# A change to a kernel

A Trainium2 kernel in Tile for eight cores. Each change is traced through the code before it is run; then its result is given, and at the end why.

## The inputs

From the reference program:

~~~python
D_MODEL = 2048
BATCH = 1
SEQ = 256
DEPTH = 1
MIX_WIDTH = D_MODEL
ATTN_WIDTH = MIX_WIDTH // 2
SSM_WIDTH = MIX_WIDTH - ATTN_WIDTH
HEAD_DIM = 128
N_HEADS = ATTN_WIDTH // HEAD_DIM
DILATED_PATTERNS = ((128, 1), (512, 4), (2048, 16))
N_BUCKETS = 32
MAX_DISTANCE = 2048
SSM_GROUP = 16
N_SSM_GROUPS = SSM_WIDTH // SSM_GROUP
SSM_STATE = 64
D_FF = 5632
EPS = 1e-6
DT_MIN = 0.001
DT_MAX = 0.1
NEG_INF = -1e30
kernel_name = 'hybrid_dilated_attn_s5_macaron'
~~~

The reference program's inputs, by name, type and shape, before any split over the cores:

~~~text
x: bfloat16 [1, 256, 2048]
ffn1_norm: bfloat16 [1, 2048]
ffn1_w_gate: bfloat16 [1, 2048, 5632]
ffn1_w_up: bfloat16 [1, 2048, 5632]
ffn1_w_down: bfloat16 [1, 5632, 2048]
mix_norm: bfloat16 [1, 2048]
w_in: bfloat16 [1, 2048, 4096]
q_norm: bfloat16 [1, 128]
k_norm: bfloat16 [1, 128]
rel_bias: bfloat16 [32, 8]
ssm_lambda_re: bfloat16 [1, 64, 64]
ssm_lambda_im: bfloat16 [1, 64, 64]
ssm_log_dt: bfloat16 [1, 64]
ssm_b_re: bfloat16 [1, 64, 64, 16]
ssm_b_im: bfloat16 [1, 64, 64, 16]
ssm_c_re: bfloat16 [1, 64, 16, 64]
ssm_c_im: bfloat16 [1, 64, 16, 64]
ssm_d: bfloat16 [1, 1024]
glu_w: bfloat16 [1, 1024, 1024]
glu_b: bfloat16 [1, 1024]
w_out: bfloat16 [1, 2048, 2048]
ffn2_norm: bfloat16 [1, 2048]
ffn2_w_gate: bfloat16 [1, 2048, 5632]
ffn2_w_up: bfloat16 [1, 2048, 5632]
ffn2_w_down: bfloat16 [1, 5632, 2048]
~~~

## The kernel

This version passes the check below. Parts that the changes do not touch are left out, as marked.

~~~python
import math
from contextlib import ExitStack
import numpy as np
import concourse.bass as bass
from concourse import mybir
from concourse.masks import make_identity
BF = mybir.dt.bfloat16
F32 = mybir.dt.float32
F16 = mybir.dt.float16
ACT = mybir.ActivationFunctionType
OP = mybir.AluOpType
AX = mybir.AxisListType
GROUPS = [list(range(8))]
EPS = 1e-6
P = 128
def input_shard_spec():
    a = ("core_a", "core_b", "hbm")
    col = (None, None, a)
    spec = {n: col for n in (
        "ffn1_w_gate", "ffn1_w_up", "ffn1_w_down",
        "ffn2_w_gate", "ffn2_w_up", "ffn2_w_down", "glu_w", "w_out")}
    for n in ("mix_norm", "ffn2_norm", "rel_bias", "ssm_d", "glu_b", "ssm_log_dt"):
# ... lines 23 to 28 left out
def _bias_rows():
    d = 255 - np.arange(384)
    dist = np.maximum(d, 0)
    df = np.maximum(dist, 16).astype(np.float32)
    large = 16 + (np.log(df / np.float32(16)) / np.float32(math.log(2048 / 16)) * np.float32(16)).astype(np.int32)
    bucket = np.where(dist < 16, dist, np.minimum(large, 31))
    cnt = (dist <= 128).astype(np.int32) + (dist % 4 == 0) + (dist % 16 == 0)
# ... lines 36 to 43 left out
def kernel(tc, ins, outs):
    nc = tc.nc
    out = outs[0]
    with ExitStack() as es:
        cst = es.enter_context(tc.sbuf_pool(name="cst", bufs=1))
        wp = es.enter_context(tc.sbuf_pool(name="wp", bufs=1))
        ap_ = es.enter_context(tc.sbuf_pool(name="act", bufs=1))
        tmp = es.enter_context(tc.sbuf_pool(name="tmp", bufs=2))
        ps = es.enter_context(tc.psum_pool(name="ps", bufs=6))
        pss = es.enter_context(tc.psum_pool(name="pss", bufs=2))
        dr = es.enter_context(tc.tile_pool(name="dr", bufs=1, space=bass.MemoryType.DRAM))
        def big():
            return ps.tile([P, 512], F32, name="big")
        def sml(shape=(P, 512), dt=F32):
            return pss.tile(list(shape), dt, name="sml")
        pid = nc.sync.partition_id()
        pid_g = nc.gpsimd.partition_id()
        su = tc.sbuf_pool(name="setup", bufs=1)
        sup = su.__enter__()
        wq = []
        def sync_dep(i, on, why):
            tc.add_manual_dep(i.ins, on.ins.name,
                              mybir.DependencyInfo(mybir.DependencyClass.Sync, mybir.DependencyReason.DATA), reason=why)
        gate = []
        def wdma(dst, src, depth=4):
            i = nc.sync.dma_start(dst, src)
            if len(wq) >= depth:
                sync_dep(i, wq[-depth], "load pacing")
            for g in gate:
                sync_dep(i, g, "load order")
            gate.clear()
            wq.append(i)
            return i
        order = es.enter_context(tc.manual_schedule(engines={
            mybir.EngineType.PE, mybir.EngineType.DVE, mybir.EngineType.Activation, mybir.EngineType.Pool,
            mybir.EngineType.SP}))
        xn = ap_.tile([P, 2, 2048], BF, name="xn")
        for h in range(2):
            for t in range(2):
                nc.sync.dma_start(xn[:, t, h * 1024:(h + 1) * 1024],
                                  ins["x"][0, t * P:(t + 1) * P, h * 1024:(h + 1) * 1024])
        sm1 = sup.tile([16, P], BF, name="sm1")
        sm = sup.tile([16, P], BF, name="sm")
        ldr = sup.tile([4, 2], BF, name="ldr")
        braw = sup.tile([P, 2, 4, 16], BF, name="braw")
        craw = sup.tile([P, 2, 64], BF, name="craw")
        par = (np.arange(P)[:, None] // 16) % 2 == (np.arange(P)[None, :] // 64)
        steps = np.concatenate([np.arange(1, 5), 4 * np.arange(1, 65)])
        consts = np.concatenate([np.tile(steps[None], (P, 1)), par], 1).astype(np.float32)
        cns_d = nc.inline_tensor((consts.view(np.uint32) >> 16).astype(np.uint16), name="cnst")
        cns = sup.tile([P, 196], BF, name="cns")
        rows_d = nc.inline_tensor(_bias_rows(), name="biasrows")
        rows = sup.tile([35, 384], BF, name="rows")
        relb = sup.tile([32, 1], BF, name="relb")
        warm = cst.tile([P, 1], F32, name="warm")
        mhalf = cst.tile([P, 8], F32, name="mhalf")
        nc.gpsimd.memset(mhalf[:], -0.5)
        def table(f):
            nc.scalar.activation(warm[:], mhalf[:, 0:1], f)
        table(ACT.Exp)
        nc.scalar.dma_start(sm1[:], ins["ffn1_norm"][0].rearrange("(k p) -> k p", p=P))
        nc.scalar.dma_start(sm[8:12, :], ins["ssm_lambda_re"][0].rearrange("(i g) p -> i (g p)", g=2))
        nc.scalar.dma_start(sm[12:16, :], ins["ssm_lambda_im"][0].rearrange("(i g) p -> i (g p)", g=2))
        nc.scalar.dma_start(ldr[:], ins["ssm_log_dt"][0].rearrange("(i g) -> i g", g=2))
        idf = cst.tile([P, P], F32, name="idf")
        make_identity(nc, idf[:])
        nc.gpsimd.dma_start(sm[0:2, :], ins["mix_norm"][0].rearrange("(k p) -> k p", p=P))
        nc.gpsimd.dma_start(sm[2:4, :], ins["ffn2_norm"][0].rearrange("(k p) -> k p", p=P))
        nc.gpsimd.dma_start(sm[4:5, :], ins["q_norm"][0:1, :])
        nc.gpsimd.dma_start(sm[5:6, :], ins["k_norm"][0:1, :])
        nc.gpsimd.dma_start(sm[6:7, :], ins["ssm_d"][0:1, :])
        nc.gpsimd.dma_start(sm[7:8, :], ins["glu_b"][0:1, :])
        nc.gpsimd.dma_start(cns[:].bitcast(mybir.dt.uint16), cns_d[:])
        wgu1 = wp.tile([P, 16, 2, 704], BF, name="wgu")
        for (c0, c1, ks) in ((0, 384, (0, 2, 4, 8, 12, 16)), (384, 704, (0, 4, 8, 12, 16))):
            for k0, k1 in zip(ks, ks[1:]):
                nk = k1 - k0
                for g, nm in enumerate(("ffn1_w_gate", "ffn1_w_up")):
                    wdma(wgu1[:, k0:k0 + nk, g, c0:c1],
                         ins[nm][0, k0 * P:(k0 + nk) * P, c0:c1].rearrange("(k p) f -> p k f", p=P))
            if not c0:
                for r, (bn, cn) in enumerate((("ssm_b_re", "ssm_c_re"), ("ssm_b_im", "ssm_c_im"))):
                    nc.sync.dma_start(braw[:, r], ins[bn][0].rearrange("(i g) p c -> (g p) i c", g=2))
                    nc.sync.dma_start(craw[:, r], ins[cn][0].rearrange("g c p -> (g c) p"))
                nc.sync.dma_start(rows[:].bitcast(mybir.dt.uint16), rows_d[:])
                nc.sync.dma_start(relb[:], ins["rel_bias"][:, :])
        xs = sup.tile([P, 2, 256], BF, name="xs")
        def load_down(nm):
            w = wp.tile([P, 44, 256], BF, name="wd")
            full = ins[nm][0].rearrange("(r f) d -> r f d", f=704)
            for j in range(5):
                for r in (0, 4):
                    wdma(w[:, j * 8 + r:j * 8 + r + 4, :], full[r:r + 4, j * P:(j + 1) * P, :].rearrange("r p d -> p r d"))
            tail = full[:, 640:704, :].rearrange("(i j) p d -> j p i d", j=2)
            for j in range(2):
                wdma(w[j * 64:(j + 1) * 64, 40:44, :], tail[j])
            return w
        wd1 = load_down("ffn1_w_down")
        win = wp.tile([P, 4, 16, P], BF, name="win")
        def load_in(s, hh=range(4)):
            for h in hh:
                wdma(win[:, s, h * 4:(h + 1) * 4], ins["w_in"][0, h * 512:(h + 1) * 512, bass.ds(pid * P + s * 1024, P)]
                     .rearrange("(k p) f -> p k f", p=P))
        wglu = wp.tile([P, 8, P], BF, name="wglu")
        wout = wp.tile([P, 16, 256], BF, name="wout")
        def load_out2():
            for h in range(1, 4):
                wdma(wout[:, h * 4:(h + 1) * 4],
                     ins["w_out"][0, h * 512:(h + 1) * 512, :].rearrange("(k p) f -> p k f", p=P))
        def load_out():
            wdma(wglu[:], ins["glu_w"][0].rearrange("(p k) f -> p k f", p=P))
            for h in range(1):
                wdma(wout[:, h * 4:(h + 1) * 4],
                     ins["w_out"][0, h * 512:(h + 1) * 512, :].rearrange("(k p) f -> p k f", p=P))
        idb = cst.tile([P, P], BF, name="idb")
        nc.vector.tensor_copy(idb[:], idf[:])
        idf32 = sup.tile([P, P], F32, name="idf32")
        nc.vector.tensor_scalar(idf32[:], idf[:], 32.0 * math.sqrt(2048.0), None, OP.mult)
        onesb = cst.tile([P, 1], BF, name="onesb")
        nc.vector.memset(onesb[:], 1.0)
        onesf = cst.tile([P, P], F32, name="onesf")
        nc.vector.memset(onesf[:], 1.0)
        ssq = cst.tile([P, 2, 4], F32, name="ssq")
        nc.vector.memset(ssq[:, :, 3:4], 2048.0 * EPS)
        junk = wp.tile([P, 2048], BF, name="wtail")
        def ssq_dve(t, c, a, b):
            nc.vector.scalar_tensor_tensor(junk[:, 0:b - a], xn[:, t, a:b], 1.0, xn[:, t, a:b], OP.mult, OP.mult,
                                           accum_out=ssq[:, t, c:c + 1])
        xg = ap_.tile([P, 16, 256], F16, name="xg")
        nc.vector.memset(xg[:, 0:2, :], 1.0)
        pz0 = big()
        dummy = lambda n: [nc.tensor.matmul(pz0[:], xg[:, 0, 0:P], xg[:, 0:2, :].rearrange("p a b -> p (a b)"),
                                            start=True, stop=True) for _ in range(n)]
        dummy(4)
        ssq_dve(0, 0, 0, 1024)
        g1ps = sml((P, 16), BF)
        nc.tensor.transpose(g1ps[:], sm1[:], idb[0:16, 0:16])
        g1t = cst.tile([P, 16], F32, name="g1t")
        xts = [ps.tile([P, 4, 256], BF, name="big") for _ in range(3)]
        for ks in (range(4, 8), range(8, 16)):
            for t in range(2):
                for k in ks:
                    nc.tensor.transpose(xts[k // 4 - 1][:, k % 4, t * P:(t + 1) * P], xn[:, t, k * P:(k + 1) * P], idb[:])
        dummy(4)
        def ssq_act(t, c, a, b):
            nc.scalar.activation(junk[:, a - 1024:b - 1024] if a >= 1024 else junk[:, 1024:1024 + b - a], xn[:, t, a:b],
                                 ACT.Square, accum_out=ssq[:, t, c:c + 1])
        ssq_act(1, 0, 0, 1024)
        ssq_dve(0, 1, 1024, 1632)
        ssq_act(0, 2, 1632, 2048)
        ssq_dve(1, 1, 1024, 1536)
        ssq_act(1, 2, 1536, 2048)
        nc.scalar.activation(g1t[:], g1ps[:], ACT.Copy, scale=1.0 / 32)
        def rsq(dst, src, n):
            nc.gpsimd.tensor_tensor(dst, src, mhalf[:, 0:n], OP.pow)
        def diags(cols, split=False, cols2=None):
            res = []
            for t in range(2):
                dg = tmp.tile([P, P], F32, name="dg")
                if split and t:
                    nc.scalar.activation(dg[:], idf[:], ACT.Copy, scale=cols[:, t:t + 1])
                else:
                    c2 = None if cols2 is None else cols2[:, t:t + 1]
                    nc.vector.tensor_scalar(dg[:], idf[:], cols[:, t:t + 1], c2, OP.mult, OP.bypass if c2 is None else OP.mult)
                res.append(dg)
            return res
        def bcast(cols, split=False, dgs=None):
            b = sml((P, 256))
            for t, dg in enumerate(dgs or diags(cols, split)):
                nc.tensor.matmul(b[:, t * P:(t + 1) * P], onesf[:], dg[:], start=True, stop=True)
            return b
        ldx = sup.tile([4, 2, 64], BF, name="ldx")
        nc.scalar.activation(ldx[:], ldr[:].unsqueeze(2).to_broadcast([4, 2, 64]), ACT.Copy)
        ms1 = cst.tile([P, 2], F32, name="ms1")
        nc.vector.tensor_reduce(ms1[:], ssq[:], AX.X, OP.add)
        rs1 = cst.tile([P, 2], F32, name="rs1")
        rsq(rs1[:], ms1[:], 2)
        dgn = sup.tile([P, 2, P], F16, name="dgn")
        nc.vector.tensor_scalar(dgn[:, 0], idf32[:], rs1[:, 0:1], None, OP.mult)
        nc.scalar.activation(dgn[:, 1], idf32[:], ACT.Copy, scale=rs1[:, 1:2])
        def x_pair(kp):
            pt = sml()
            for kq in range(2):
                for t in range(2):
                    nc.tensor.matmul(pt[:, kq * 256 + t * P:kq * 256 + (t + 1) * P],
                                     xn[:, t, (2 * kp + kq) * P:(2 * kp + kq + 1) * P], dgn[:, t], start=True, stop=True)
            for kq in range(2):
                k = 2 * kp + kq
                src = pt[:, kq * 256:(kq + 1) * 256]
                if kp % 2:
                    nc.scalar.activation(xg[:, k, :], src, ACT.Copy, scale=g1t[:, k:k + 1])
                else:
                    nc.vector.tensor_scalar(xg[:, k, :], src, g1t[:, k:k + 1], None, OP.mult)
        rbp = big()
        for t in range(2):
            nc.tensor.matmul(rbp[:, t * P:(t + 1) * P], xg[:, 0, 0:P], dgn[:, t], start=True, stop=True)
        x_pair(0)
        rb1 = ap_.tile([P, 256], F32, name="rb1")
        nc.scalar.activation(rb1[:], rbp[:, 0:256], ACT.Copy)
        x_pair(1)
        for k in range(4, 16):
            nc.vector.scalar_tensor_tensor(xg[:, k, :], xts[k // 4 - 1][:, k % 4, :], g1t[:, k:k + 1], rb1[:], OP.mult, OP.mult)
        em = cst.tile([P, 8, 4, 2, 16], BF, name="em")
        nc.gpsimd.memset(em[:], 0.0)
        ctb = cst.tile([P, 2, P], BF, name="ctb")
        ktz = cst.tile([P, 4, P], BF, name="ktz")
        nc.gpsimd.memset(ktz[:], 0.0)
        dgd = cst.tile([P, P], BF, name="dgd")
        ptz = cst.tile([P, 4, 8, P], BF, name="ptz")
        nc.gpsimd.memset(ptz[:], 0.0)
        xin = cst.tile([P, 2, 4, 64], BF, name="xin")
        nc.gpsimd.memset(xin[:, :, :, 0:1], 0.0)
        nc.gpsimd.tensor_copy(xs[:], xn[:, :, bass.ds(pid_g * 256, 256)])
        sbc = ap_.tile([P, 256], F32, name="sbc")
        scol = cst.tile([P, 2], F32, name="scol")
        s2n = cst.tile([P, 2], F32, name="s2n")
        s2r = cst.tile([P, 2], F32, name="s2r")
        nc.vector.tensor_scalar(sbc[:], rb1[:], 32.0, 1.0 / 512, OP.min, OP.mult)
        nc.vector.tensor_scalar(scol[:], rs1[:], 1.0 / math.sqrt(2048.0), math.sqrt(2048.0) / 16, OP.min, OP.mult)
        c4 = lambda t: t.rearrange("p (a b) -> p a b", b=64)
        scb = smt = gqk = gz = cosf = sinf = rt = bias = bias_load = skew_store = None
        def setup():
            nonlocal scb, smt, gqk, gz, cosf, sinf, rt, bias, bias_load, skew_store
            G = nc.vector
            s4 = lambda n, *sh: sup.tile([P, *sh, 4], F32, name=n)
            MAGIC = 12582912.0
            C1 = 6.28125
            C2 = 2 * math.pi - C1
            def reduce_angle(ang, r_, n_):
                G.tensor_scalar(n_[:], ang, 1.0 / (2 * math.pi), MAGIC, OP.mult, OP.add)
                G.tensor_scalar(n_[:], n_[:], MAGIC, None, OP.subtract)
                G.scalar_tensor_tensor(r_[:], n_[:], -C1, ang, OP.mult, OP.add)
                G.scalar_tensor_tensor(r_[:], n_[:], -C2, r_[:], OP.mult, OP.add)
                G.tensor_scalar(r_[:], r_[:], 3.1415925, -3.1415925, OP.min, OP.max)
            smps = sml((P, 20), BF)
            nc.tensor.transpose(smps[:, 0:16], sm[0:16, :], idb[0:16, 0:16])
            nc.tensor.transpose(smps[:, 16:20], ldx[:].rearrange("a b c -> a (b c)"), idb[0:4, 0:4])
            yield 0
            smt = cst.tile([P, 20], F32, name="smt")
            nc.vector.tensor_copy(smt[:], smps[:])
            gqk = cst.tile([P, 1], F32, name="gqk")
            nc.vector.scalar_tensor_tensor(gqk[:], smt[:, 4:5], math.sqrt(P), smt[:, 5:6], OP.mult, OP.mult)
            nc.vector.tensor_scalar(dgd[:], idb[:], smt[:, 6:7], None, OP.mult)
            lre, lim = smt[:, 8:12], smt[:, 12:16]
            dt = s4("dt")
            nc.scalar.activation(dt[:], smt[:, 16:20], ACT.Exp)
            hpi = sup.tile([P, 1], F32, name="hpi")
            nc.vector.memset(hpi[:], math.pi / 2)
            lsq = sup.tile([P, 2, 4], F32, name="lsq")
            nc.vector.tensor_tensor(lsq[:].rearrange("p a b -> p (a b)"), smt[:, 8:16], smt[:, 8:16], OP.mult)
            th, ad, rlq = s4("th"), s4("ad"), s4("rlq")
            G.tensor_tensor(th[:], lim, dt[:], OP.mult)
            G.tensor_tensor(ad[:], lre, dt[:], OP.mult)
            G.tensor_tensor(rlq[:], lsq[:, 0], lsq[:, 1], OP.add)
            thn, thr = s4("thn"), s4("thr")
            adj = sup.tile([P, 4, 4], F32, name="adj")
            bj = lambda c: c.unsqueeze(1).to_broadcast([P, 4, 4])
            G.tensor_tensor(adj[:], bj(ad[:]), cns[:, 0:4].unsqueeze(2).to_broadcast([P, 4, 4]), OP.mult)
            mag = sup.tile([P, 4, 4], F32, name="mag")
            nc.scalar.activation(mag[:], adj[:], ACT.Exp)
            reduce_angle(th[:], thr, thn)
            nc.vector.reciprocal(rlq[:], rlq[:])
            nc.vector.scalar_tensor_tensor(s2n[:], scol[:], 1.0 / 2048, scol[:], OP.mult, OP.mult)
            rsq(s2r[:], s2n[:], 2)
            ang = sup.tile([P, 4, 68], F32, name="ang")
            an = sup.tile([P, 4, 68], F32, name="an")
            ar_ = sup.tile([P, 4, 68], F32, name="ar")
# ... lines 311 to 313 left out
            si = cst.tile([P, 4, 68], F32, name="si")
            co = cst.tile([P, 4, 68], F32, name="co")
            nc.scalar.activation(si[:], ar_[:], ACT.Sin)
            G.scalar_tensor_tensor(an[:], ar_[:], -1.0, ar_[:], OP.mult, OP.max)
            nc.scalar.activation(co[:], an[:], ACT.Sin, bias=hpi[:], scale=-1.0)
            yield 10
            pw = sup.tile([P, 5, 2, 4], F32, name="pw")
# ... lines 321 to 330 left out
            G.scalar_tensor_tensor(t2[:, 1], zr[:], -1.0, lim, OP.mult, OP.mult)
            G.tensor_tensor(t1[:], t1[:], t2[:], OP.add)
            G.tensor_tensor(cf[:], t1[:], rlq[:].unsqueeze(1).to_broadcast([P, 2, 4]), OP.mult)
            pr, pi = pw[:, 0:4, 0], pw[:, 0:4, 1]
            q1, q2 = sup.tile([P, 2, 4, 4], F32, name="q1"), sup.tile([P, 2, 4, 4], F32, name="q2")
# ... lines 336 to 339 left out
            pc = sup.tile([P, 2, 4, 4], F32, name="pc")
            G.tensor_tensor(pc[:], q1[:], q2[:], OP.add)
            w4 = lambda a: a.unsqueeze(3).to_broadcast([P, 4, 4, 16])
            b4 = lambda r: braw[:, r].unsqueeze(1).to_broadcast([P, 4, 4, 16])
            e1 = sup.tile([P, 2, 4, 4, 16], F32, name="g1")
            e2 = sup.tile([P, 2, 4, 4, 16], F32, name="g2")
# ... lines 346 to 350 left out
            em5 = em[:].rearrange("p (j r) i g c -> p j r i g c", r=2)
            for r, op in ((0, OP.subtract), (1, OP.add)):
                for h in range(2):
                    sl = slice(h * 64, (h + 1) * 64)
                    G.tensor_tensor(em5[sl, :, r, :, h, :], e1[sl, r], e2[sl, r], op)
            cmk = sup.tile([P, 2, 2, 64], BF, name="cmk")
# ... lines 357 to 359 left out
            rl = sup.tile([35, P], BF, name="rl")
            nc.vector.memset(rl[32:35, :], 1.0)
            nc.vector.tensor_copy(rl[0:32, :], relb[:].to_broadcast([32, P]))
            scb = cst.tile([P, 2, 4, 64], BF, name="scb")
# ... lines 364 to 367 left out
            rt = cst.tile([P, 2, 4, 64], F32, name="rt")
# ... lines 369 to 371 left out
            yield 2
            bps = sml((P, 384))
            nc.tensor.matmul(bps[:], rl[:], rows[:], start=True, stop=True)
            skew = dr.tile([1, 384], F32, name="skew")
            parts = []
            for c0, c1 in ((0, 256), (256, 384)):
                bsb = tmp.tile([P, 256], F32, name="f1")
                nc.scalar.activation(bsb[:, 0:c1 - c0], bps[:, c0:c1], ACT.Copy)
                parts.append((c0, c1, bsb))
            bias = cst.tile([P, 256], F32, name="bias")
            skew_store = lambda: [nc.sync.dma_start(skew[0:1, c0:c1], t[0:1, 0:c1 - c0]) for c0, c1, t in parts]
            def bias_load():
                src = skew[0:1, 1:257]
                return nc.sync.dma_start(bias[:], bass.AP(src.tensor, src.offset, [[1, P], [1, 256]]))
            cps = sml((P, 2, P), BF)
            for r in range(2):
                nc.tensor.transpose(cps[:, r], cmk[:, r].rearrange("p a b -> p (a b)"), idb[:])
            ctf = sup.tile([P, 2, P], F32, name="ctf")
            nc.vector.tensor_copy(ctb[:, 0], cps[:, 0])
            nc.vector.tensor_scalar(ctb[:, 1], cps[:, 1], -1.0, None, OP.mult)
            nc.vector.tensor_copy(ctf[:], cps[:])
            gz = cst.tile([P, 4, 2, P], BF, name="gz")
            g1, g2 = sup.tile([P, 4, 4, 32], F32, name="g1"), sup.tile([P, 4, 4, 32], F32, name="g2")
            c3 = lambda r: ctf[:, r].rearrange("p (i c) -> p i c", i=4).unsqueeze(1).to_broadcast([P, 4, 4, 32])
            p3 = lambda r: pw[:, 1:5, r].unsqueeze(3).to_broadcast([P, 4, 4, 32])
            gv = gz[:].rearrange("p t r (i x) -> p t r i x", x=32)
            G.tensor_tensor(g1[:], c3(0), p3(0), OP.mult)
            G.tensor_tensor(g2[:], c3(1), p3(1), OP.mult)
            G.tensor_tensor(gv[:, :, 0], g1[:], g2[:], OP.subtract)
            yield 3
            eps_ = sml((P, 8, P), BF)
            for j in range(8):
                nc.tensor.transpose(eps_[:, j, :], em[:, j].rearrange("p i g c -> p (i g c)"), idb[:])
            for i in range(4):
                nc.vector.tensor_copy(ptz[32 * i:32 * i + 32, i], eps_[32 * i:32 * i + 32])
# ... lines 407 to 411 left out
        def hid_buffers(dt):
            return (ap_.tile([P, 8, 3, 256], dt, name="hidA"), [ap_.tile([P, 8, 256], dt, name=f"hidB{j}") for j in range(2)],
                    ap_.tile([P, 8, 256], dt, name="hidT"))
        hidA, hidB, hidT = hid_buffers(F16)
        hg = [ap_.tile([P, 8, 256], F16, name=f"hg{d}") for d in range(2)]
        st1 = ap_.tile([P, 8, 2], F32, name="st1")
        st2 = ap_.tile([P, 8, 2], F32, name="st2")
# ... lines 419 to 422 left out
        def next_collective(tiles, n):
            nonlocal cc
            coll.close()
            cc = coll.enter_context(tc.collective(replica_groups=GROUPS, shared_outs=[t[:] for t in tiles], sems=n))
            sems[:] = list(cc.sems)
        def gather(dst, src, pat="R p f -> S p R f", **kw):
            s = sems.pop(0)
            cc.remote_dma_broadcast_einops(dst, src, remote_sem=s, repeat=pat, **kw)
            cc.wait_inc(s, 16, acquire=[dst])
        def ffn_hidden(wgu, mov, korder, finish, dt, hA, hB, hT, hooks, halves=False):
            wt_ = wp.tile([P, 2048], BF, name="wtail")
            wt = wt_[:].rearrange("p (k f) -> p k f", f=P)
            pA = [big() for _ in range(3)]
            for n, k in enumerate(korder):
                for j in range(3):
                    for g in range(2):
                        nc.tensor.matmul(pA[j][:, g * 256:(g + 1) * 256], wgu[:, k, g, j * P:(j + 1) * P], mov(k),
                                         start=(n == 0 and g == 0), stop=(n == 15), skip_group_check=True)
                hooks(n)
            hA_l = ap_.tile([P, 3, 256], dt, name="hAl")
            for j in range(3):
                finish(pA[j][:, 0:256], pA[j][:, 256:512], hA_l[:, j, :])
            gather(hA[:], hA_l[:], "R p j f -> S p R j f")
            hooks(16)
            kk = list(enumerate(korder))
            pB = [big() for _ in range(2)]
            pT = big()
            def tail_copy(k0, k1):
                for g in range(2):
                    nc.vector.tensor_copy(wt[:, k0:k1, g * 64:(g + 1) * 64], wgu[:, k0:k1, g, 640:704])
            def mm_b(j, part):
                for n, k in part:
                    for g in range(2):
                        nc.tensor.matmul(pB[j][:, g * 256:(g + 1) * 256], wgu[:, k, g, (3 + j) * P:(4 + j) * P], mov(k),
                                         start=(n == 0 and g == 0), stop=(n == 15), skip_group_check=True)
            def mm_t(part):
                for n, k in part:
                    nc.tensor.matmul(pT[:, 0:256], wt[:, k, :], mov(k), start=(n == 0), stop=(n == 15), skip_group_check=True)
            def done_b(j):
                hB_l = tmp.tile([P, 256], dt, name="hBl")
                finish(pB[j][:, 0:256], pB[j][:, 256:512], hB_l[:])
                gather(hB[j][:], hB_l[:])
                hooks(17 + j)
            if halves:
                tail_copy(0, 16)
                for part in (kk[:8], kk[8:]):
                    for j in range(2):
                        mm_b(j, part)
                        if part[0][0]:
                            done_b(j)
                mm_t(kk)
            else:
                tail_copy(0, 16)
                for j in range(2):
                    mm_b(j, kk)
                    done_b(j)
                mm_t(kk)
            hT_l = tmp.tile([P, 256], dt, name="hBl")
            finish(pT[0:64, 0:256], pT[64:128, 0:256], hT_l[0:64, :], 0, 64)
            gather(hT[0:64], hT_l[0:64, :])
        def hid_tiles(hA, hB, hT):
            res = [(hA[:, r, j, :], j * 8 + r) for j in range(3) for r in range(8)]
            for j in range(2):
                res += [(hB[j][:, r, :], (3 + j) * 8 + r) for r in range(8)]
            res += [(hT[:, 2 * i, :], 40 + i) for i in range(4)]
            return res
        def finish1(pg, pu, dst, lo=0, hi=P):
            s1_ = tmp.tile([P, 256], F32, name="f2")
            nc.scalar.activation(s1_[lo:hi], pg, ACT.Silu)
            nc.vector.scalar_tensor_tensor(dst, pu, 1.0 / 64, s1_[lo:hi], OP.mult, OP.mult)
        gen = setup()
        def hooks1(n):
            if n == 13:
                table(ACT.Silu)
            if n in (3, 5, 11, 16, 18):
                next(gen)
        ffn_hidden(wgu1, lambda k: xg[:, k, :], list(range(16)), finish1, F16, hidA, hidB, hidT, hooks1, True)
        load_in(3)
        load_in(0, range(3))
        xo = ap_.tile([P, 2, 256], F32, name="xo")
        for d in range(2):
            pt = sml((P, 256), BF)
            for t in range(2):
                nc.tensor.transpose(pt[:, t * P:(t + 1) * P], xs[:, t, d * P:(d + 1) * P], idb[:])
            nc.scalar.activation(xo[:, d, :], pt[:], ACT.Copy)
        table(ACT.Gelu_apprx_tanh)
        nc.scalar.activation(hidT[64:128, 0:8:2, :], hidT[0:64, 1:8:2, :], ACT.Copy)
        h1 = ap_.tile([P, 2, 256], F32, name="h1")
        kt = hid_tiles(hidA, hidB, hidT)
        def norm_send(h, gcol, dsts, stdst, tagn, dt, scale, s2n):
            sq = mix.tile([P, 2, 256], BF, name="sq")
            def half(d):
                i = None
                if scale is not None:
                    hb = tmp.tile([P, 256], dt, name="hb")
                    i = nc.vector.scalar_tensor_tensor(hb[:], h[:, d, :], smt[:, gcol + d:gcol + d + 1], scale[:],
                                                       OP.mult, OP.mult)
                    gather(dsts[d], hb[:])
                nc.scalar.activation(sq[:, d, :], h[:, d, :], ACT.Square)
                return i
            def stats():
                sp = sml((P, 2))
                for t in range(2):
                    for d in range(2):
                        nc.tensor.matmul(sp[:, t:t + 1], sq[:, d, t * P:(t + 1) * P], onesb[:, 0:1],
                                         start=(d == 0), stop=(d == 1))
                sl = cst.tile([P, 2], F32, name="sl" + tagn)
                gate.append(nc.vector.tensor_scalar(sl[:], sp[:], 256.0 * EPS, None, OP.add))
                gather(stdst[:], sl[:])
                ss = cst.tile([P, 2], F32, name="ss" + tagn)
                nc.vector.tensor_reduce(ss[:], stdst[:].rearrange("p r t -> p t r"), AX.X, OP.add)
                rs = cst.tile([P, 2], F32, name="rs" + tagn)
                rsq(rs[:], ss[:], 2)
                return ss, rs
            return half, stats
        pD = [big() for _ in range(2)]
        def down(d, lo, hi):
            for n in range(lo, hi):
                m, kb = kt[n]
                nc.tensor.matmul(pD[d][:, 0:256], wd1[:, kb, d * P:(d + 1) * P], m, start=(n == 0), stop=(n == 43))
# ... lines 543 to 547 left out
        mix = es.enter_context(tc.sbuf_pool(name="mix", bufs=1, reuse_waits="tile"))
        half, stats = norm_send(h1, 0, [t[:] for t in hg], st1, "a", F16, sbc, s2n)
        def down_done(d):
            nc.vector.scalar_tensor_tensor(h1[:, d, :], pD[d][:, 0:256], 32.0, xo[:, d, :], OP.mult, OP.add)
            gate[:] = [half(d)]
        down(1, 0, 14)
# ... lines 554 to 558 left out
        def keep_warm(n):
            pz = big()
            for _ in range(n):
                nc.tensor.matmul(pz[:, 0:256], idb[:], xg[:, 0, :], start=True, stop=True)
        pU, pQ, pV = big(), big(), big()
        pK = None
        def proj(s, d, rr=range(8)):
            for r in rr:
                k = 2 * r + d
                st, sp_ = (d == 0 and r == 0), (d == 1 and r == 7)
                if s == 3:
                    nc.tensor.matmul(pU[:, 0:256], win[:, 3, k, :], hg[d][:, r, :], start=st, stop=sp_)
                elif s < 2:
                    nc.tensor.matmul((pQ, pK)[s][:, 0:256], win[:, s, k, :], hg[d][:, r, :], start=st, stop=sp_)
                else:
                    for t in range(2):
                        nc.tensor.matmul(pV[:, t * P:(t + 1) * P], hg[d][:, r, t * P:(t + 1) * P], win[:, 2, k, :],
                                         start=(st and t == 0), stop=sp_, skip_group_check=True)
# ... lines 577 to 584 left out
        wgu2 = wp.tile([P, 16, 2, 704], BF, name="wgu")
        def load_gu2(d, c0, c1, rr=(0, 4), nr=4):
            for r0 in rr:
                for g, nm in enumerate(("ffn2_w_gate", "ffn2_w_up")):
                    wdma(wgu2[:].rearrange("p (r d) g f -> p r d g f", d=2)[:, r0:r0 + nr, d, g, c0:c1],
                         ins[nm][0].rearrange("(r d p) f -> p r d f", d=2, p=P)[:, r0:r0 + nr, d, c0:c1])
# ... lines 591 to 596 left out
        def taps(i):
            nc.vector.tensor_copy(ktz[32 * i:32 * i + 32, :, 32 * i:32 * i + 32], kps[:, :, i, :])
# ... lines 599 to 603 left out
        pus = mix.tile([P, 256], F32, name="pus")
# ... lines 605 to 608 left out
        us = mix.tile([P, 64, 4], BF, name="us")
# ... lines 610 to 612 left out
        em2 = cst.tile([P, 2], F32, name="em2")
        nc.vector.tensor_tensor(em2[:], ssm[:], s2n[:], OP.mult)
        nc.vector.tensor_scalar(em2[:], em2[:], EPS * P, None, OP.mult)
        rsx = cst.tile([P, 2], F32, name="rsx")
        nc.vector.tensor_tensor(rsx[:], rs0[:], s2r[:], OP.mult)
        mix3 = ap_.tile([P, 3, 8, 256], BF, name="hidA")
        yall, gyall, atall = (mix3[:, i] for i in range(3))
        xnr = ap_.tile([P, 2, 8, 256], BF, name="xn")
# ... lines 621 to 628 left out
        sqk = mix.tile([P, 2, 256], BF, name="sq")
        qs = mix.tile([P, 256], F32, name="qs")
        ks = mix.tile([P, 256], F32, name="ks")
# ... lines 632 to 647 left out
        rqk = cst.tile([P, 4], F32, name="rqk")
        for t in range(2):
            nc.scalar.activation(rqk[:, t:4:2], sp4[:, t:4:2], ACT.Identity, bias=em2[:, t:t + 1])
        r4 = cst.tile([P, 4], F32, name="r4")
        rsq(r4[:], rqk[:], 4)
        sq_ = [mix.tile([P, 256], F32, name=f"sq{t}") for t in range(2)]
        def scores(t):
            n = (t + 1) * P
            pS = big() if t else sml()
            nc.tensor.matmul(pS[:, 0:n], qs[:, t * P:(t + 1) * P], ks[:, 0:n], start=True, stop=True)
            nc.scalar.activation(sq_[t][:, 0:n], pS[:, 0:n], ACT.Copy)
        scores(1)
        m1 = mix.tile([P, 2, 256], BF, name="m1")
        m2 = mix.tile([P, 2, 256], BF, name="m2")
        zz = mix.tile([P, 2, 256], BF, name="zz")
        w4_ = lambda t: t.rearrange("p r (a b) -> p r a b", b=64)
        cos1 = scb[:, 1]
        X = [pX[r][:, 0:256] for r in range(2)]
# ... lines 666 to 683 left out
        yg = mix.tile([P, 256], BF, name="yg")
# ... lines 685 to 689 left out
        vs = mix.tile([P, 2, P], BF, name="vs")
# ... lines 691 to 695 left out
        irq = cst.tile([P, 2], F32, name="irq")
        nc.vector.tensor_tensor(irq[:], rqk[:, 0:2], r4[:, 0:2], OP.mult)
        nrq = cst.tile([P, 2], F32, name="nrq")
        nc.vector.tensor_scalar(nrq[:], r4[:, 0:2], -1.0, None, OP.mult)
        bq = [mix.tile([P, 256], F32, name=nm) for nm in ("pus", "ks")]
# ... lines 701 to 704 left out
        for t in (1, 0):
            n = (t + 1) * P
            lgs[t] = mix.tile([P, 256], F32, name=f"lg{t}")
            nc.vector.tensor_tensor(lgs[t][:, 0:n], sq_[t][:, 0:n], rkb[:, 0:n], OP.mult)
        nms, nlgs = [None, None], [None, None]
        for t in (1, 0):
            n = (t + 1) * P
            nlgs[t] = mix.tile([P, 256], F32, name=f"nlg{t}")
            nms[t] = cst.tile([P, 1], F32, name=f"nm{t}")
            nc.vector.tensor_tensor_reduce(nlgs[t][:, 0:n], lgs[t][:, 0:n], bq[t][:, 0:n], -1.0, 3.0e38, OP.add, OP.min, nms[t][:])
        for t in (1, 0):
            n = (t + 1) * P
            nc.vector.tensor_tensor(nms[t][:], nms[t][:], r4[:, t:t + 1], OP.mult)
            pe = mix.tile([P, 256], F32, name=f"pe{t}")
            sm_ = cst.tile([P, 1], F32, name=f"sme{t}")
# ... lines 720 to 722 left out
        hb_ = cst.tile([P, 1], F32, name="hbias")
        nc.vector.tensor_scalar(hb_[:], smt[:, 7:8], 0.5, None, OP.mult)
        yh = mix.tile([P, 256], F32, name="yh")
        nc.vector.tensor_scalar(yh[:], yg[:], 0.5, None, OP.mult)
        pbl = [None, None]
        def probs(t):
            n = (t + 1) * P
            nc.vector.reciprocal(sm_l[t][:], sm_l[t][:])
            pb = mix.tile([P, 256], BF, name=f"pb{t}")
            nc.vector.tensor_scalar(pb[:, 0:n], pbs[t][:, 0:n], sm_l[t][:], None, OP.mult)
            pbl[t] = pb
# ... lines 734 to 738 left out
        pts = [None, None]
        def glu(lo, hi):
            for r in range(lo, hi):
                nc.tensor.matmul(pG[:, 0:256], wglu[:, r, :], yall[:, r, :], start=(r == 0), stop=(r == 7))
        def prob_t(t):
            n = (t + 1) * P
            tp = sml((P, 256), BF)
            for b in range(t + 1):
                nc.tensor.transpose(tp[:, b * P:(b + 1) * P], pbl[t][:, b * P:(b + 1) * P], idb[:])
            pts[t] = mix.tile([P, 256], BF, name=f"pt{t}")
            nc.scalar.activation(pts[t][:, 0:n], tp[:, 0:n], ACT.Copy)
        glu(0, 8)
        tg = mix.tile([P, 256], F32, name="qs")
        nc.scalar.activation(tg[:], pG[:, 0:256], ACT.Tanh, bias=hb_[:], scale=0.5)
        gy = mix.tile([P, 256], BF, name="gy")
# ... lines 754 to 762 left out
        at = mix.tile([P, 256], BF, name="at")
# ... lines 764 to 767 left out
        h2 = ap_.tile([P, 2, 256], F32, name="h2")
        h1g_ = mix.tile([P, 512], F32, name="sqk")
# ... lines 770 to 774 left out
        pW = [big() for _ in range(2)]
        def proj_out(src, base, d, rr=range(8)):
            for r in rr:
                i = nc.tensor.matmul(pW[d][:, 0:256], wout[:, base + r, d * P:(d + 1) * P], src[:, r, :],
                                     start=(base == 8 and r == 0), stop=(base == 0 and r == 7))
            return i
# ... lines 781 to 783 left out
        for d in range(2):
# ... lines 785 to 787 left out
            hb = tmp.tile([P, 256], BF, name="hb")
# ... lines 789 to 795 left out
        def h2_transposes(d):
            for t in range(2):
                nc.tensor.transpose(hT[:, t * 256 + d * P:t * 256 + (d + 1) * P], h2[:, d, t * P:(t + 1) * P], idf[:])
# ... lines 799 to 805 left out
        xgr = ap_.tile([P, 2, 8, 256], BF, name="xg")
# ... lines 807 to 809 left out
        def hooks2(n):
            nonlocal rb2, rs2, hrs, h2n
            if n == 1:
                _, rs2 = stats2()
                hrs = cst.tile([P, 2], F32, name="hrs")
# ... lines 815 to 817 left out
                h2n = ap_.tile([P, 2, 256], F32, name="xo")
# ... lines 819 to 821 left out
            if n == 13:
                b2 = bcast(rs2)
                rb2 = ap_.tile([P, 256], F32, name="rb")
                nc.vector.tensor_copy(rb2[:], b2[:])
        def finish2(pg, pu, dst, lo=0, hi=P):
            t1_ = tmp.tile([P, 256], F32, name="f1")
            nc.vector.tensor_tensor(t1_[0:hi - lo], pg, rb2[0:hi - lo], OP.mult)
            s1_ = tmp.tile([P, 256], F32, name="f2")
            nc.scalar.activation(s1_[lo:hi], t1_[0:hi - lo], ACT.Silu)
            nc.vector.tensor_tensor(dst, pu, s1_[lo:hi], OP.mult)
# ... lines 832 to 834 left out
        pF = [big() for _ in range(2)]
        def down2(t, lo, hi):
            for n in range(lo, hi):
                m, kb = kt2[n]
                nc.tensor.matmul(pF[t][:, 0:256], m[:, t * P:(t + 1) * P], wd2[:, kb, :], start=(n == 0), stop=(n == 43))
        def down2_done(t):
            ob = tmp.tile([P, 256], BF, name="hb")
            nc.vector.scalar_tensor_tensor(ob[:], pF[t][:, 0:256], hrs[:, t:t + 1], h2n[:, t, :], OP.mult, OP.add)
            step = 64 if t else P
            for p0 in range(0, P, step):
                gather(oall[t][p0:p0 + step], ob[p0:p0 + step])
                nc.sync.dma_start(out[0, t * P + p0:t * P + p0 + step, :],
                                  oall[t][p0:p0 + step].rearrange("p r d -> p (r d)"))
# ... lines 848 to 854 left out
~~~

## The check

Each version is built for the chip and then run in the instruction-level simulator with its race detector on. The run must end, and the outputs must be finite and agree with the reference within bounds. A version can fail by a data race, a semaphore race, a deadlock, NaN or inf, wrong values, a read of memory that it has not written, or a refusal by the build. The simulator fills memory that was never written with NaN and refuses most reads of bytes that still belong to an earlier tile. Tile gives a tile its slot at its first write; tiles of one tag take their slots in the order in which the code first writes them, while other ready work may be reordered; a deadlock over slots is found when the kernel is built. The race detector takes semaphore waits and drains, with what follows from them, as order. Queue order serves between TensorE's matmuls and transposes, except in the row-tile case below; on another engine it does not order a compute instruction's write after an earlier compute instruction's read, whatever the distance. It also counts as data races, when nothing orders them, two engines on one PSUM bank and 32-partition quadrant, reads included; two matmuls from different row tiles of one tiling mode into one bank and quadrant; and two Pool instructions in which different Q7 cores both read or both write the same 16 partitions, the cores being counted from each operand's start partition. A wait on an engine's compute instruction covers its earlier compute instructions. Most reads of SBUF or PSUM bytes last written under another tensor's name are refused, padding included.

## Change 1, to the kernel above

~~~diff
--- before.py
+++ after.py
@@ -78,10 +78,10 @@
             mybir.EngineType.PE, mybir.EngineType.DVE, mybir.EngineType.Activation, mybir.EngineType.Pool,
             mybir.EngineType.SP}))
         xn = ap_.tile([P, 2, 2048], BF, name="xn")
-        for h in range(2):
+        def load_x(c0, c1):
             for t in range(2):
-                nc.sync.dma_start(xn[:, t, h * 1024:(h + 1) * 1024],
-                                  ins["x"][0, t * P:(t + 1) * P, h * 1024:(h + 1) * 1024])
+                nc.sync.dma_start(xn[:, t, c0:c1], ins["x"][0, t * P:(t + 1) * P, c0:c1])
+        load_x(0, 512)
         sm1 = sup.tile([16, P], BF, name="sm1")
         sm = sup.tile([16, P], BF, name="sm")
         ldr = sup.tile([4, 2], BF, name="ldr")
@@ -115,12 +115,14 @@
         nc.gpsimd.dma_start(sm[7:8, :], ins["glu_b"][0:1, :])
         nc.gpsimd.dma_start(cns[:].bitcast(mybir.dt.uint16), cns_d[:])
         wgu1 = wp.tile([P, 16, 2, 704], BF, name="wgu")
-        for (c0, c1, ks) in ((0, 384, (0, 2, 4, 8, 12, 16)), (384, 704, (0, 4, 8, 12, 16))):
+        for (c0, c1, ks) in ((0, 384, (0, 2, 4, 6, 8, 10, 12, 16)), (384, 704, (0, 4, 8, 12, 16))):
             for k0, k1 in zip(ks, ks[1:]):
                 nk = k1 - k0
                 for g, nm in enumerate(("ffn1_w_gate", "ffn1_w_up")):
                     wdma(wgu1[:, k0:k0 + nk, g, c0:c1],
                          ins[nm][0, k0 * P:(k0 + nk) * P, c0:c1].rearrange("(k p) f -> p k f", p=P))
+                if not c0 and k1 in (4, 8):
+                    load_x(k1 * P, 2 * k1 * P)
             if not c0:
                 for r, (bn, cn) in enumerate((("ssm_b_re", "ssm_c_re"), ("ssm_b_im", "ssm_c_im"))):
                     nc.sync.dma_start(braw[:, r], ins[bn][0].rearrange("(i g) p c -> (g p) i c", g=2))
@@ -155,45 +157,44 @@
             for h in range(1):
                 wdma(wout[:, h * 4:(h + 1) * 4],
                      ins["w_out"][0, h * 512:(h + 1) * 512, :].rearrange("(k p) f -> p k f", p=P))
+        ones = sup.tile([P, 512], F16, name="ones")
+        nc.vector.memset(ones[:], 1.0)
         idb = cst.tile([P, P], BF, name="idb")
         nc.vector.tensor_copy(idb[:], idf[:])
-        idf32 = sup.tile([P, P], F32, name="idf32")
-        nc.vector.tensor_scalar(idf32[:], idf[:], 32.0 * math.sqrt(2048.0), None, OP.mult)
+        pz0 = big()
+        dummy = lambda n: [nc.tensor.matmul(pz0[:], ones[:, 0:P], ones[:], start=True, stop=True) for _ in range(n)]
+        dummy(4)
+        g1ps = sml((P, 16), BF)
+        nc.tensor.transpose(g1ps[:], sm1[:], idb[0:16, 0:16])
+        g1t = cst.tile([P, 16], F32, name="g1t")
+        nc.vector.tensor_copy(g1t[:], g1ps[:])
+        xg = ap_.tile([P, 16, 256], BF, name="xg")
+        def x_tiles(k0, n=4):
+            xt = ps.tile([P, 4, 256], BF, name="big")
+            for t in range(2):
+                for k in range(n):
+                    nc.tensor.transpose(xt[:, k, t * P:(t + 1) * P], xn[:, t, (k0 + k) * P:(k0 + k + 1) * P], idb[:])
+            for k in range(n):
+                g = g1t[:, k0 + k:k0 + k + 1]
+                if k % 2:
+                    nc.scalar.activation(xg[:, k0 + k, :], xt[:, k, :], ACT.Copy, scale=g)
+                else:
+                    nc.vector.tensor_scalar(xg[:, k0 + k, :], xt[:, k, :], g, None, OP.mult)
+        x_tiles(0)
         onesb = cst.tile([P, 1], BF, name="onesb")
         nc.vector.memset(onesb[:], 1.0)
         onesf = cst.tile([P, P], F32, name="onesf")
         nc.vector.memset(onesf[:], 1.0)
+        idf32 = sup.tile([P, P], F32, name="idf32")
+        nc.vector.tensor_scalar(idf32[:], idf[:], 32.0 * math.sqrt(2048.0), None, OP.mult)
         ssq = cst.tile([P, 2, 4], F32, name="ssq")
+        nc.vector.memset(ssq[:], 0.0)
         nc.vector.memset(ssq[:, :, 3:4], 2048.0 * EPS)
         junk = wp.tile([P, 2048], BF, name="wtail")
-        def ssq_dve(t, c, a, b):
-            nc.vector.scalar_tensor_tensor(junk[:, 0:b - a], xn[:, t, a:b], 1.0, xn[:, t, a:b], OP.mult, OP.mult,
-                                           accum_out=ssq[:, t, c:c + 1])
-        xg = ap_.tile([P, 16, 256], F16, name="xg")
-        nc.vector.memset(xg[:, 0:2, :], 1.0)
-        pz0 = big()
-        dummy = lambda n: [nc.tensor.matmul(pz0[:], xg[:, 0, 0:P], xg[:, 0:2, :].rearrange("p a b -> p (a b)"),
-                                            start=True, stop=True) for _ in range(n)]
-        dummy(4)
-        ssq_dve(0, 0, 0, 1024)
-        g1ps = sml((P, 16), BF)
-        nc.tensor.transpose(g1ps[:], sm1[:], idb[0:16, 0:16])
-        g1t = cst.tile([P, 16], F32, name="g1t")
-        xts = [ps.tile([P, 4, 256], BF, name="big") for _ in range(3)]
-        for ks in (range(4, 8), range(8, 16)):
-            for t in range(2):
-                for k in ks:
-                    nc.tensor.transpose(xts[k // 4 - 1][:, k % 4, t * P:(t + 1) * P], xn[:, t, k * P:(k + 1) * P], idb[:])
-        dummy(4)
-        def ssq_act(t, c, a, b):
-            nc.scalar.activation(junk[:, a - 1024:b - 1024] if a >= 1024 else junk[:, 1024:1024 + b - a], xn[:, t, a:b],
-                                 ACT.Square, accum_out=ssq[:, t, c:c + 1])
-        ssq_act(1, 0, 0, 1024)
-        ssq_dve(0, 1, 1024, 1632)
-        ssq_act(0, 2, 1632, 2048)
-        ssq_dve(1, 1, 1024, 1536)
-        ssq_act(1, 2, 1536, 2048)
-        nc.scalar.activation(g1t[:], g1ps[:], ACT.Copy, scale=1.0 / 32)
+        def square_sums(c, a, b):
+            nc.vector.scalar_tensor_tensor(junk[:, 0:b - a], xn[:, 0, a:b], 1.0, xn[:, 0, a:b], OP.mult, OP.mult,
+                                           accum_out=ssq[:, 0, c:c + 1])
+            nc.scalar.activation(junk[:, 1024:1024 + b - a], xn[:, 1, a:b], ACT.Square, accum_out=ssq[:, 1, c:c + 1])
         def rsq(dst, src, n):
             nc.gpsimd.tensor_tensor(dst, src, mhalf[:, 0:n], OP.pow)
         def diags(cols, split=False, cols2=None):
@@ -215,34 +216,27 @@
         ldx = sup.tile([4, 2, 64], BF, name="ldx")
         nc.scalar.activation(ldx[:], ldr[:].unsqueeze(2).to_broadcast([4, 2, 64]), ACT.Copy)
         ms1 = cst.tile([P, 2], F32, name="ms1")
-        nc.vector.tensor_reduce(ms1[:], ssq[:], AX.X, OP.add)
         rs1 = cst.tile([P, 2], F32, name="rs1")
-        rsq(rs1[:], ms1[:], 2)
         dgn = sup.tile([P, 2, P], F16, name="dgn")
-        nc.vector.tensor_scalar(dgn[:, 0], idf32[:], rs1[:, 0:1], None, OP.mult)
-        nc.scalar.activation(dgn[:, 1], idf32[:], ACT.Copy, scale=rs1[:, 1:2])
-        def x_pair(kp):
-            pt = sml()
-            for kq in range(2):
-                for t in range(2):
-                    nc.tensor.matmul(pt[:, kq * 256 + t * P:kq * 256 + (t + 1) * P],
-                                     xn[:, t, (2 * kp + kq) * P:(2 * kp + kq + 1) * P], dgn[:, t], start=True, stop=True)
-            for kq in range(2):
-                k = 2 * kp + kq
-                src = pt[:, kq * 256:(kq + 1) * 256]
-                if kp % 2:
-                    nc.scalar.activation(xg[:, k, :], src, ACT.Copy, scale=g1t[:, k:k + 1])
-                else:
-                    nc.vector.tensor_scalar(xg[:, k, :], src, g1t[:, k:k + 1], None, OP.mult)
-        rbp = big()
-        for t in range(2):
-            nc.tensor.matmul(rbp[:, t * P:(t + 1) * P], xg[:, 0, 0:P], dgn[:, t], start=True, stop=True)
-        x_pair(0)
         rb1 = ap_.tile([P, 256], F32, name="rb1")
-        nc.scalar.activation(rb1[:], rbp[:, 0:256], ACT.Copy)
-        x_pair(1)
-        for k in range(4, 16):
-            nc.vector.scalar_tensor_tensor(xg[:, k, :], xts[k // 4 - 1][:, k % 4, :], g1t[:, k:k + 1], rb1[:], OP.mult, OP.mult)
+        sbc = ap_.tile([P, 256], F32, name="sbc")
+        scol = cst.tile([P, 2], F32, name="scol")
+        s2n = cst.tile([P, 2], F32, name="s2n")
+        s2r = cst.tile([P, 2], F32, name="s2r")
+        def rms1():
+            nc.vector.tensor_reduce(ms1[:], ssq[:], AX.X, OP.add)
+            rsq(rs1[:], ms1[:], 2)
+            nc.gpsimd.tensor_copy(xs[:], xn[:, :, bass.ds(pid_g * 256, 256)])
+        def rms1_diag():
+            nc.vector.tensor_scalar(dgn[:, 0], idf32[:], rs1[:, 0:1], None, OP.mult)
+            nc.scalar.activation(dgn[:, 1], idf32[:], ACT.Copy, scale=rs1[:, 1:2])
+            nc.vector.tensor_scalar(scol[:], rs1[:], 1.0 / math.sqrt(2048.0), math.sqrt(2048.0) / 16, OP.min, OP.mult)
+        def rms1_rows():
+            rbp = sml((P, 256))
+            for t in range(2):
+                nc.tensor.matmul(rbp[:, t * P:(t + 1) * P], ones[:, 0:P], dgn[:, t], start=True, stop=True)
+            nc.scalar.activation(rb1[:], rbp[:], ACT.Copy, scale=1.0 / 32)
+            nc.vector.tensor_scalar(sbc[:], rb1[:], 1.0, 1.0 / 16, OP.min, OP.mult)
         em = cst.tile([P, 8, 4, 2, 16], BF, name="em")
         nc.gpsimd.memset(em[:], 0.0)
         ctb = cst.tile([P, 2, P], BF, name="ctb")
@@ -253,13 +247,6 @@
         nc.gpsimd.memset(ptz[:], 0.0)
         xin = cst.tile([P, 2, 4, 64], BF, name="xin")
         nc.gpsimd.memset(xin[:, :, :, 0:1], 0.0)
-        nc.gpsimd.tensor_copy(xs[:], xn[:, :, bass.ds(pid_g * 256, 256)])
-        sbc = ap_.tile([P, 256], F32, name="sbc")
-        scol = cst.tile([P, 2], F32, name="scol")
-        s2n = cst.tile([P, 2], F32, name="s2n")
-        s2r = cst.tile([P, 2], F32, name="s2r")
-        nc.vector.tensor_scalar(sbc[:], rb1[:], 32.0, 1.0 / 512, OP.min, OP.mult)
-        nc.vector.tensor_scalar(scol[:], rs1[:], 1.0 / math.sqrt(2048.0), math.sqrt(2048.0) / 16, OP.min, OP.mult)
         c4 = lambda t: t.rearrange("p (a b) -> p a b", b=64)
         scb = smt = gqk = gz = cosf = sinf = rt = bias = bias_load = skew_store = None
         def setup():
@@ -470,6 +457,8 @@
                         mm_b(j, part)
                         if part[0][0]:
                             done_b(j)
+                    if not part[0][0]:
+                        hooks(19)
                 mm_t(kk)
             else:
                 tail_copy(0, 16)
@@ -487,14 +476,28 @@
             res += [(hT[:, 2 * i, :], 40 + i) for i in range(4)]
             return res
         def finish1(pg, pu, dst, lo=0, hi=P):
+            t1_ = tmp.tile([P, 256], F32, name="f1")
+            nc.vector.tensor_tensor(t1_[0:hi - lo], pg, rb1[0:hi - lo], OP.mult)
             s1_ = tmp.tile([P, 256], F32, name="f2")
-            nc.scalar.activation(s1_[lo:hi], pg, ACT.Silu)
-            nc.vector.scalar_tensor_tensor(dst, pu, 1.0 / 64, s1_[lo:hi], OP.mult, OP.mult)
+            nc.scalar.activation(s1_[lo:hi], t1_[0:hi - lo], ACT.Silu)
+            t2_ = tmp.tile([P, 256], F32, name="f3")
+            nc.vector.scalar_tensor_tensor(t2_[lo:hi], pu, 1.0 / 64, rb1[lo:hi], OP.mult, OP.mult)
+            nc.vector.tensor_tensor(dst, t2_[lo:hi], s1_[lo:hi], OP.mult)
         gen = setup()
         def hooks1(n):
+            if n in (2, 6, 8):
+                x_tiles({2: 4, 6: 8, 8: 12}[n])
+            if n == 3:
+                square_sums(0, 0, 1024)
+            if n == 8:
+                square_sums(1, 1024, 2048)
+                rms1()
+            if n == 10:
+                rms1_diag()
             if n == 13:
                 table(ACT.Silu)
-            if n in (3, 5, 11, 16, 18):
+                rms1_rows()
+            if n in (3, 10, 16, 18, 19):
                 next(gen)
         ffn_hidden(wgu1, lambda k: xg[:, k, :], list(range(16)), finish1, F16, hidA, hidB, hidT, hooks1, True)
         load_in(3)
~~~

### Trace

1. Hunks in order.
 - x loads: `load_x` fills `xn` in three column ranges.
 - wgu1 loop: `ks` is split finer, and `load_x` is called at `k1` 4 and 8.
 - Preamble: new `ones` (sup, F16, 1 KiB); `x_tiles` uses tag `big`; `xg` becomes BF; `ssq` is cleared; `square_sums` writes `junk` (tag `wtail`).
 - RMS: `rms1`, `rms1_diag` and `rms1_rows` replace `x_pair` and `rbp`; `rbp` moves to tag `sml`; `xs`, `sbc` and `scol` move into them.
 - `ffn_hidden`: `hooks(19)` after the first half.
 - `finish1`: tags `f1` and `f3` of `tmp`, plus `rb1`.
 - `hooks1`: a new schedule.

2. Is every column of `xn` loaded before use? `load_x(0, 512)` covers k 0–3. At `k1 == 4` the range is 512–1024, and at 8 it is 1024–2048. `x_tiles(0)` reads 0–511; the hooks at n=2, 6 and 8 read 512–1023, 1024–1535 and 1536–2047. The `ks` tuple contains both 4 and 8. All 2048 columns are written by name, and Tile orders the DMA before each read.

3. Is `xg[:, k]` ready for its matmul? Matmuls n=0 to n=3 use k=0–3 from `x_tiles(0)`. Hook 2 writes k=4–7 before n=4, hook 6 writes 8–11 before n=8, and hook 8 writes 12–15 before n=12. No k is read unwritten.

4. `big` has six slots. First writes in order: pz0, xt0, pA0–2, xt4 (six), then xt8 takes pz0's slot and xt12 takes xt0's. pz0 ends after four dummies, and xt0 after its eight transposes and four copies. pB0, pB1 and pT follow on released tiles. For `sml`: g1ps, smps (held from n=3 to n=10), then rbp at n=13 in g1ps's slot, released by the `g1t` copy. No cycle arises there.

5. In `x_tiles`, VectorE reads even k and ScalarE odd k of one PSUM bank. The Trainium skill's PSUM page counts even read against read as a collision on one bank and quadrant. Both read the same tile, and Tile serialises any two engines on one bank of one tensor. That closes the conflict.

6. `wtail`: `wt_ = wp.tile(...)` is called before `junk` is first written at n=3. The slot goes at first write, and `wt`'s first write is `tail_copy`, after n=15. So `junk` comes first, with its last write at n=8. Columns 0–1023 and 1024–2047 are split between the engines.

7. Values: `ssq` columns 0 and 1 get sums, column 2 is 0 and column 3 is 2048·EPS. `dgn` is 32·sqrt(2048)·rs1, and the row sum over `ones` times 1/32 gives r. Formerly `rb1` held 32r with `g1t` divided by 32. `sbc` was min(32r, 32)/512 and is now min(r, 1)/16, which is equal. `finish1` computes silu(pg·r)·(pu·r/64), which matches. The BF `xg` costs only rounding.

8. Segment 2 of `setup` reads `scol` at n=10; `rms1_diag()` writes it earlier in the same hook. The result `rs1` comes from n=8. The five `next(gen)` calls now fall at 3, 10, 16, then 19, then 18, because `hooks(19)` stands after the first half and `done_b(1)` calls `hooks(18)` in the second. The count is still five.

9. That order matters for tag `f1`. At `hooks(18)` two `bsb` tiles take both `f1` slots, and `skew_store` reads them later. Then the tail calls `finish1`, whose `t1_` needs an `f1` slot. VectorE must therefore wait for the skew DMAs on SP. SP first issues `load_in(3)` and `load_in(0, range(3))`, which depend only on earlier loads. A cycle needs `skew_store` behind a load gated by `half(d)` or `stats`. The call is in left-out lines, so a deadlock is possible but not shown.

10. Operands of the tail: `pu` is PSUM partitions 64–127 and `rb1[0:64]` is SBUF, so there is one PSUM input and one SBUF tensor. The final product has two SBUF inputs, both starting at partition 0. Legal.

11. Space: `f3` adds 2 × 1024 = 2048 bytes to `tmp`, a pool that lives through the whole kernel. The printed tiles, per partition:
 - `wp`: wgu 45056 + wd 22528 + win 16384 + wglu 2048 + wout 8192 + wtail 4096 = 98304.
 - `act`: xn 8192, xg 8192, rb1 and sbc 2048, hidA 12288, hidB 8192, hidT 4096, hg 8192, st1 and st2 128, hAl 1536, xo, h1 and h2 6144, rb 1024 = 60032.
 - `tmp` before: dg 1024, f1 2048, f2 2048, hBl 1024, hb 1024 = 7168.
 - `cst`: em 2048, ptz 8192, ktz 1024, xin 1024, si and co 2176, scb 1024, rt 2048, bias 1024, gz 2048, ctb 512, idf and onesf 1024, idb and dgd 512, small ones about 400 = about 23060.

12. `mix`, opened while those stay open: sq 1024, pus 1024, us 512, qs and ks 2048, sq0 and sq1 2048, m1, m2 and zz 3072, yg 512, vs 512, lg 2048, nlg 2048, pe 2048, yh 1024, pb 1024, pt 1024, gy and at 1024, sqk 2048 = 23040. Before: 98304 + 60032 + 7168 + 23060 + 23040 = about 211604. After: about 213652.

13. The Trainium skill's SBUF page gives about 208 KiB usable of 224 KiB, that is 212992. The old printed total leaves about 1390 bytes; the new one exceeds the limit by about 660. Reused names such as `pus`, `ks`, `qs`, `hidA`, `xn` and `xo` already share storage and are counted once. Is anything removed in exchange? `idf32` stays, `ones` is added to `sup`, and `xg` keeps its size. Nothing persistent shrinks. Left-out tiles can only add, though they also make the exact limit less certain, since the passing kernel did fit.

14. Weighing: the data flow, values, PSUM slots and operands close. Two build-time risks remain. The `f3` growth overruns the stated space on printed tiles alone. The `f1` wait on `skew_store` could close a cycle, but it hangs on unseen lines. The space overrun ranks first, and the forecast is a refusal by the build, with real doubt over the exact limit.

Verdict before the run: the build refuses it (chance of passing: 36 in 100).

### Result

The version was refused by the build.

~~~text
ValueError: Not enough space for pool "mix" with 22.5 kb per partition, max_allocated=0 in MemoryType.SB. There was 21.0625 kb per partition left
Pool allocated at kernel.py:633
~~~

## Trying a fix

Steps 11 to 13 found it. The message wants 22.5 kb for `mix` with 21.0625 kb left, 1472 bytes short; `f3` added 2048 to `tmp`. The repair drops `f3` and, against step 9's risk, `f1`: `finish1` works in one `f2` tile.

~~~diff
--- before.py
+++ after.py
@@ -477,11 +477,9 @@
             return res
         def finish1(pg, pu, dst, lo=0, hi=P):
-            t1_ = tmp.tile([P, 256], F32, name="f1")
-            nc.vector.tensor_tensor(t1_[0:hi - lo], pg, rb1[0:hi - lo], OP.mult)
             s1_ = tmp.tile([P, 256], F32, name="f2")
-            nc.scalar.activation(s1_[lo:hi], t1_[0:hi - lo], ACT.Silu)
-            t2_ = tmp.tile([P, 256], F32, name="f3")
-            nc.vector.scalar_tensor_tensor(t2_[lo:hi], pu, 1.0 / 64, rb1[lo:hi], OP.mult, OP.mult)
-            nc.vector.tensor_tensor(dst, t2_[lo:hi], s1_[lo:hi], OP.mult)
+            nc.vector.tensor_tensor(s1_[lo:hi], pg, rb1[lo:hi], OP.mult)
+            nc.scalar.activation(s1_[lo:hi], s1_[lo:hi], ACT.Silu)
+            nc.vector.scalar_tensor_tensor(s1_[lo:hi], s1_[lo:hi], 1.0 / 64, rb1[lo:hi], OP.mult, OP.mult)
+            nc.vector.tensor_tensor(dst, pu, s1_[lo:hi], OP.mult)
         gen = setup()
         def hooks1(n):
~~~

Without `f3`, 23.0625 kb is left for the 22.5 kb of `mix`. The product silu(pg·r)·r/64·pu is unchanged, and its in-place steps are full overlaps that Tile orders between the engines. `finish1` takes no `f1` slot, so it cannot wait for `skew_store`. In the tail, `lo` is 0 and `pu` is the only PSUM input of the last product. What remains is a fault hidden behind the space error, in the new hook order or a left-out line. Chance of passing: 77 in 100.

The patched version passed the check.

The run confirms that the space fits without `f3` and that the in-place values stay within bounds; the patched version was not run on a chip. The patch cures the fault. It gives up one overlap: the scaling by `rb1` now waits for `ACT.Silu`, where `t2_` could be formed beside it. The run does not show that dropping `f1` was needed.

## Why change 1 failed

The rule that decides is about space: a pool opened later must fit in what the pools still open leave. A tag of its own in `tmp` takes `bufs=2` slots, and `tmp` is open in the same `ExitStack` when `mix` is opened. Before the change `finish1` had only `f2`, and `mix` had 576 bytes to spare. `ones`, 1024 bytes in `sup`, stays in the patched version, which passes, so it is not the fault.

On a chip. The build refuses this version, so no program exists and nothing reaches a chip.

The trace in hindsight. The forecast was right. Steps 11 to 13 decided it: `f3` as 2048 lasting bytes, and a `mix` sum of 23040. Step 13's overrun, "about 660", counts printed tiles only; the true shortfall is 812 bytes larger, which lie in left-out tiles or padding the sum could not see, or in the usable limit taken from the skill page. That `sup` is closed before `mix` rests on left-out lines. The message gives the room left for `mix`, not the limit itself. The `f1` cycle of step 9 stays unsettled: the call of `skew_store` is left out, and the build stopped at the space. The patched version has no such hold, because `finish1` no longer uses `f1`.

To carry over. When a change gives a temporary a new tag in a pool that stays open while later pools are allocated, multiply its size by `bufs` and compare that with the room left for each pool opened after it. Before sharing an existing tag instead, check which tiles of that tag are held for a later read.
